# A change to a kernel

A Trainium2 kernel in Tile. Each change is traced through the code before it is run; then its result is given, and at the end why.

## The inputs

From the reference program:

~~~python
D_MODEL = 1024
BATCH = 1
SEQ = 512
DEPTH = 2
HEAD_DIM = 64
D_RNN = D_MODEL // 2
H_RNN = D_RNN // HEAD_DIM
RNN_BLOCK = D_RNN // H_RNN
CONV_W = 4
RG_C = 8.0
H_FOX = (D_MODEL // 2) // HEAD_DIM
FOX_W = H_FOX * HEAD_DIM
H_SB = D_MODEL // HEAD_DIM
SB_W = H_SB * HEAD_DIM
D_FF = 11 * D_MODEL // 4
Q_BLOCK = 128
RMS_EPS = 1e-6
N_EVEN = (DEPTH + 1) // 2
N_ODD = DEPTH // 2
HY_IN = 2 * D_RNN + 3 * FOX_W + H_FOX
HY_MIX = D_RNN + FOX_W
kernel_name = "hybrid_rglru_fox_stickbreak_macaron"
_drawn_inputs = setup_inputs
def setup_inputs(seed: int = 0) -> dict:
    key = jax.random.key(seed)
    ks = jax.random.split(key, 20)
    f32 = jnp.float32
    def nrm(k, shape, fan_in):
        return jax.random.normal(k, shape, f32) * (fan_in ** -0.5)
    a0 = jax.random.uniform(ks[9], (N_EVEN, D_RNN), f32, 0.9, 0.999)
    return {
        "x": jax.random.normal(ks[0], (BATCH, SEQ, D_MODEL), f32),
        "ffn_norm": 1.0 + 0.05 * jax.random.normal(ks[1], (DEPTH, 2, D_MODEL), f32),
        "ffn_w_in": nrm(ks[2], (DEPTH, 2, D_MODEL, 2 * D_FF), D_MODEL),
        "ffn_w_out": nrm(ks[3], (DEPTH, 2, D_FF, D_MODEL), D_FF),
        "mix_norm": 1.0 + 0.05 * jax.random.normal(ks[4], (DEPTH, D_MODEL), f32),
        "hy_w_in": nrm(ks[5], (N_EVEN, D_MODEL, HY_IN), D_MODEL),
        "rg_conv_w": nrm(ks[6], (N_EVEN, CONV_W, D_RNN), CONV_W),
        "rg_conv_b": 0.02 * jax.random.normal(ks[7], (N_EVEN, D_RNN), f32),
        "rg_gate_w": nrm(ks[8], (N_EVEN, 2, H_RNN, RNN_BLOCK, RNN_BLOCK), RNN_BLOCK),
        "rg_gate_b": 0.02 * jax.random.normal(ks[10], (N_EVEN, 2, D_RNN), f32),
        "rg_lambda": jnp.log(a0) - jnp.log1p(-a0),
        "fox_fgate_b": jax.random.uniform(ks[11], (N_EVEN, H_FOX), f32, 1.0, 4.0),
        "fox_qk_norm": 1.0 + 0.05 * jax.random.normal(ks[12], (N_EVEN, 2, HEAD_DIM), f32),
        "hy_w_out": nrm(ks[13], (N_EVEN, HY_MIX, D_MODEL), HY_MIX),
        "sb_w_qkv": nrm(ks[14], (N_ODD, D_MODEL, 3 * SB_W), D_MODEL),
        "sb_w_out": nrm(ks[15], (N_ODD, SB_W, D_MODEL), SB_W),
    }
def setup_inputs(seed=0):
    import zlib
    import numpy as np
    out = dict(_drawn_inputs(seed))
    spreads = {}
    factors = {'rg_conv_b': 2.729, 'rg_gate_b': 28.57, 'fox_qk_norm': 4.743}
    for name, (base, spread) in spreads.items():
        noise = np.random.default_rng([zlib.crc32(name.encode()), seed]).standard_normal(out[name].shape)
        drawn = base * np.exp(spread * noise) if base else spread * noise
        out[name] = __import__('jax').numpy.asarray(drawn.astype(out[name].dtype))
    for name, factor in factors.items():
        out[name] = (out[name] * factor).astype(out[name].dtype)
    return out
~~~

## The kernel

This version passes the check below.

~~~python
from contextlib import ExitStack
import numpy as np
import concourse.bass as bass
import concourse.tile as tile
from concourse import mybir
from concourse._compat import with_exitstack
from concourse.masks import make_identity
F32 = mybir.dt.float32
F32R = mybir.dt.float32r
AF = mybir.ActivationFunctionType
ALU = mybir.AluOpType
AX = mybir.AxisListType
P = 128
S = 512
D = 1024
KT = D // P
DFF = 2816
NF = DFF // P
NB = S // P
HD = 64
H_FOX = 8
H_SB = 16
EPS = 1e-6
NEG = -1.0e30
PSUM = bass.MemoryType.PSUM
G0 = 0
CW0 = 48
CB0 = 64
GB0 = 68
LA0 = 76
QK0 = 80
FB0 = 82
NPAR = 83
@with_exitstack
def kernel_body(ctx: ExitStack, tc: tile.TileContext, x, par, ffn_in, ffn_out,
                      hy_ug, hy_qkv, hy_f, rg_w, hy_out, sb_qk, sb_v, sb_out, out):
    nc = tc.nc
    V, A, G, T, SY = nc.vector, nc.scalar, nc.gpsimd, nc.tensor, nc.sync
    const = ctx.enter_context(tc.tile_pool(name="const", bufs=1))
    state = ctx.enter_context(tc.tile_pool(name="state", bufs=1))
    wp = ctx.enter_context(tc.tile_pool(name="wp", bufs=1))
    ps = ctx.enter_context(tc.tile_pool(name="ps", bufs=1, space=PSUM))
    def psum(tag, bufs):
        return ps.tile([P, S], F32, tag=tag, bufs=bufs, name=tag)
    def pmm():
        return psum("mm", 4)
    par_sb = const.tile([P, NPAR], F32, name="par_sb")
    SY.dma_start(out=par_sb, in_=par)
    def pcol(c):
        return par_sb[:, c:c + 1]
    ident = const.tile([P, P], F32, name="ident")
    make_identity(nc, ident)
    identr = const.tile([P, P], F32R, name="identr")
    V.tensor_copy(out=identr, in_=ident)
    mhalf = const.tile([P, 16], F32, name="mhalf")
    V.memset(mhalf, -0.5)
    ones = const.tile([P, 1], F32, name="ones")
    V.memset(ones, 1.0)
    zero = const.tile([P, 1], F32, name="zero")
    V.memset(zero, 0.0)
    mask_c = const.tile([P, P], F32R, name="mask_c")
    mask_s = const.tile([P, P], F32R, name="mask_s")
    xT = [state.tile([P, S], F32, name=f"x{k}") for k in range(KT)]
    xh = [None] * KT
    xl = [None] * KT
    def split(src, n, name, between=None):
        raw = wp.tile([P, D], F32, tag="raw", bufs=3, name="raw_" + name)
        hi = wp.tile([P, D], F32R, tag="hi", bufs=4, name="hi_" + name)
        lo = wp.tile([P, D], F32R, tag="lo", bufs=4, name="lo_" + name)
        step = n if between is None else n // len(between)
        for i, c in enumerate(range(0, n, step)):
            cs = slice(c, c + step)
            SY.dma_start(out=raw[:, cs], in_=src[:, cs])
            if between is not None:
                between[i]()
            A.copy(out=hi[:, cs], in_=raw[:, cs])
            V.tensor_tensor(out=lo[:, cs], in0=raw[:, cs], in1=hi[:, cs].bitcast(F32), op=ALU.subtract)
        return hi, lo
    def mm3(pt, pairs, start=True):
        n = len(pairs)
        for i, ((ah, al), (bh, bl)) in enumerate(pairs):
            T.matmul(out=pt, lhsT=ah, rhs=bh, start=(start and i == 0), stop=False)
            T.matmul(out=pt, lhsT=ah, rhs=bl, start=False, stop=False)
            T.matmul(out=pt, lhsT=al, rhs=bh, start=False, stop=(i == n - 1))
    def cols(w, k, c0=0, n=P, width=P):
        return tuple(t[:, k * width + c0:k * width + c0 + n] for t in w)
    acc = [None]
    def prep(k, g, first=False):
        sq = state.tile([P, S], F32, tag="sq", bufs=1, name="sq")
        if first:
            G.tensor_tensor(out=sq, in0=xT[k], in1=xT[k], op=ALU.mult)
        else:
            A.activation(out=sq, in_=xT[k], func=AF.Square)
        xh[k] = state.tile([P, S], F32R, tag=f"xh{k}", name=f"xh{k}")
        xl[k] = state.tile([P, S], F32R, tag=f"xl{k}", name=f"xl{k}")
        gc = pcol(G0 + g * KT + k)
        A.activation(out=xh[k], in_=xT[k], func=AF.Identity, scale=gc)
        V.scalar_tensor_tensor(out=xl[k], in0=xT[k], scalar=gc, in1=xh[k].bitcast(F32),
                               op0=ALU.mult, op1=ALU.subtract)
        if k == 0:
            acc[0] = state.tile([P, S], F32, tag="acc", bufs=1, name="acc")
            G.tensor_copy(out=acc[0], in_=sq)
        else:
            (V if first else G).tensor_tensor(out=acc[0], in0=acc[0], in1=sq, op=ALU.add)
    def rstd(need_bcast=True):
        pt = psum("t", 2)
        for tb in range(NB):
            T.matmul(out=pt[:, tb:tb + 1], lhsT=acc[0][:, tb * P:(tb + 1) * P], rhs=ones,
                     start=True, stop=True)
        rt = state.tile([P, NB], F32, tag="rt", bufs=2, name="rt")
        V.tensor_scalar(out=rt, in0=pt[:, :NB], scalar1=1.0 / D, scalar2=EPS, op0=ALU.mult, op1=ALU.add)
        G.tensor_tensor(out=rt, in0=rt, in1=mhalf[:, :NB], op=ALU.pow)
        pb = psum("t", 2)
        for tb in range(NB):
            T.transpose(out=pb[:, tb * P:(tb + 1) * P], in_=rt[:, tb:tb + 1].broadcast_to([P, P]),
                        identity=ident)
        rb = state.tile([P, S], F32, tag="rb", bufs=1, name="rb")
        A.copy(out=rb, in_=pb)
        return rt, rb
    def xp(k, sl=slice(None)):
        return (xh[k][:, sl], xl[k][:, sl])
    def proj(w, pt):
        mm3(pt, [(cols(w, k), xp(k)) for k in range(KT)])
    def ffn(f, g_next, last=False, between=None):
        with ExitStack() as es:
            gp = es.enter_context(tc.tile_pool(name=f"ffn{f}", bufs=1))
            gh, gl = [], []
            rb = None
            for j in range(NF):
                pa, pb = pmm(), pmm()
                proj(split(ffn_in[f, j, 0], D, "wa", between if j == 0 else None), pa)
                if j == 0:
                    _, rb = rstd()
                proj(split(ffn_in[f, j, 1], D, "wb"), pb)
                a = gp.tile([P, S], F32, tag="a", bufs=2, name="a")
                b = gp.tile([P, S], F32, tag="b", bufs=2, name="b")
                V.tensor_tensor(out=a, in0=pa, in1=rb, op=ALU.mult)
                A.activation(out=a, in_=a, func=AF.Silu)
                V.tensor_tensor(out=b, in0=pb, in1=rb, op=ALU.mult)
                V.tensor_tensor(out=b, in0=b, in1=a, op=ALU.mult)
                h = gp.tile([P, S], F32R, name=f"gh{j}")
                l = gp.tile([P, S], F32R, name=f"gl{j}")
                A.copy(out=h, in_=b)
                V.tensor_tensor(out=l, in0=b, in1=h.bitcast(F32), op=ALU.subtract)
                gh.append(h)
                gl.append(l)
                if f == 0 and j == 3:
                    channel_consts()
            for d in range(KT):
                po = pmm()
                pairs = []
                for c in range(0, NF, KT):
                    n = min(KT, NF - c)
                    w = split(ffn_out[f, d, :, c * P:(c + n) * P], n * P, "wo")
                    pairs += [(cols(w, k), (gh[c + k], gl[c + k])) for k in range(n)]
                mm3(po, pairs)
                V.scalar_tensor_tensor(out=xT[d], in0=po, scalar=0.5, in1=xT[d], op0=ALU.mult, op1=ALU.add)
                if last:
                    SY.dma_start(out=out[d], in_=xT[d])
                else:
                    prep(d, g_next)
    kap = const.tile([P, 4], F32, name="kap")
    gq = const.tile([P, 2], F32, name="gq")
    def channel_consts():
        t4 = [const.tile([P, 4], F32, name=f"t4{i}") for i in range(4)]
        la = par_sb[:, LA0:LA0 + 4]
        A.activation(out=t4[0], in_=la, func=AF.Abs)
        A.activation(out=t4[1], in_=t4[0], func=AF.Sigmoid)
        A.activation(out=kap, in_=t4[0], func=AF.Sigmoid, scale=-1.0)
        log1p_exp(t4[1], kap, t4[2], t4[3])
        V.tensor_scalar(out=t4[0], in0=la, scalar1=-1.0, scalar2=0.0, op0=ALU.mult, op1=ALU.max)
        V.tensor_tensor(out=kap, in0=kap, in1=t4[0], op=ALU.add)
        V.tensor_scalar(out=kap, in0=kap, scalar1=-4.0, scalar2=None, op0=ALU.mult)
        V.tensor_scalar(out=gq[:, 0:1], in0=pcol(QK0), scalar1=HD ** -0.5, scalar2=None, op0=ALU.mult)
        V.tensor_copy(out=gq[:, 1:2], in_=pcol(QK0 + 1))
    def log1p_exp(sp, sm, ww, pp):
        V.tensor_scalar(out=sp, in0=sp, scalar1=1.0, scalar2=None, op0=ALU.add)
        V.reciprocal(out=sp, in_=sp)
        V.tensor_tensor(out=sm, in0=sm, in1=sp, op=ALU.mult)
        V.tensor_tensor(out=ww, in0=sm, in1=sm, op=ALU.mult)
        V.tensor_scalar(out=pp, in0=ww, scalar1=1.0 / 17.0, scalar2=None, op0=ALU.mult)
        for q in range(15, 2, -2):
            V.scalar_tensor_tensor(out=pp, in0=pp, scalar=1.0 / q, in1=ww, op0=ALU.add, op1=ALU.mult)
        V.scalar_tensor_tensor(out=sm, in0=pp, scalar=1.0, in1=sm, op0=ALU.add, op1=ALU.mult)
        V.tensor_scalar(out=sm, in0=sm, scalar1=2.0, scalar2=None, op0=ALU.mult)
    def hybrid(g_next):
        with ExitStack() as es:
            mp = es.enter_context(tc.tile_pool(name="hy", bufs=1))
            def wk(name, dt=F32):
                return mp.tile([P, S + 4], dt, tag="wk", bufs=10, name=name)
            rt = rb = None
            y = []
            def y_tile():
                return tuple(mp.tile([P, S], F32R, tag="y", bufs=16, name="y") for _ in range(2))
            wg = []
            def gate_weights():
                raw = wp.tile([P, 2, 4, P], F32, tag="raw", bufs=3, name="wg_raw")
                G.memset(raw, 0.0)
                for hb in range(2):
                    sl = slice(hb * HD, (hb + 1) * HD)
                    SY.dma_start(out=raw[sl, :, :, sl], in_=rg_w[hb])
                wg.extend(mp.tile([P, 2, 4, P], F32R, tag=f"t{c}1", name=f"wg{c}") for c in "hl")
                A.copy(out=wg[0], in_=raw)
                V.tensor_tensor(out=wg[1], in0=raw, in1=wg[0].bitcast(F32), op=ALU.subtract)
            def rnn_in(i):
                nonlocal rt, rb
                pu = pmm()
                proj(split(hy_ug[i], D, "wu"), pu)
                if i == 0:
                    rt, rb = rstd()
                pg = pmm()
                proj(split(hy_ug[4 + i], D, "wgt"), pg)
                u = wk("u")
                G.memset(u[:, 0:3], 0.0)
                V.tensor_tensor(out=u[:, 3:3 + S], in0=pu, in1=rb, op=ALU.mult)
                gs = wk("gs")[:, :S]
                V.tensor_tensor(out=gs, in0=pg, in1=rb, op=ALU.mult)
                return u, gs
            def rnn_conv(i, u):
                xc = wk("xc")[:, :S]
                A.activation(out=xc, in_=u[:, 3:3 + S], func=AF.Identity, scale=pcol(CW0 + 4 * i + 3),
                             bias=pcol(CB0 + i))
                for j in range(3):
                    V.scalar_tensor_tensor(out=xc, in0=u[:, j:j + S], scalar=pcol(CW0 + 4 * i + j), in1=xc,
                                           op0=ALU.mult, op1=ALU.add)
                ch = wk("ch", F32R)[:, :S]
                cl = wk("cl", F32R)[:, :S]
                A.copy(out=ch, in_=xc)
                V.tensor_tensor(out=cl, in0=xc, in1=ch.bitcast(F32), op=ALU.subtract)
                return xc, ch, cl
            def rnn_gelu(gs):
                ge = wk("ge")[:, :S]
                A.activation(out=ge, in_=gs, func=AF.Square)
                V.tensor_scalar(out=ge, in0=ge, scalar1=0.044715, scalar2=1.0, op0=ALU.mult, op1=ALU.add)
                V.tensor_tensor(out=ge, in0=ge, in1=gs, op=ALU.mult)
                A.activation(out=ge, in_=ge, func=AF.Sigmoid, scale=2.0 * (2.0 / np.pi) ** 0.5)
                V.tensor_tensor(out=ge, in0=ge, in1=gs, op=ALU.mult)
                return ge
            def rnn_rec(i, xc, ch, cl, ge):
                pr, pi = pmm(), pmm()
                for g, pt in ((0, pr), (1, pi)):
                    mm3(pt, [((wg[0][:, g, i], wg[1][:, g, i]), (ch, cl))])
                r = wk("r")[:, :S]
                ig = wk("ig")[:, :S]
                A.activation(out=r, in_=pr, func=AF.Sigmoid, bias=pcol(GB0 + i))
                A.activation(out=ig, in_=pi, func=AF.Sigmoid, bias=pcol(GB0 + 4 + i))
                A.activation(out=r, in_=r, func=AF.Tanh, scale=kap[:, i:i + 1])
                V.tensor_tensor(out=ig, in0=ig, in1=xc, op=ALU.mult)
                rec = wk("rec")[:, :S]
                a = wk("dec")[:, :S]
                V.tensor_scalar(out=rec, in0=r, scalar1=-1.0, scalar2=1.0, op0=ALU.mult, op1=ALU.add)
                V.reciprocal(out=rec, in_=rec)
                V.scalar_tensor_tensor(out=a, in0=r, scalar=1.0, in1=rec, op0=ALU.add, op1=ALU.mult)
                A.activation(out=r, in_=r, func=AF.Sqrt, scale=-4.0)
                V.tensor_tensor(out=ig, in0=ig, in1=rec, op=ALU.mult)
                V.tensor_tensor(out=r, in0=r, in1=ig, op=ALU.mult)
                V.tensor_tensor_scan(out=rec, data0=a, data1=r, initial=0.0, op0=ALU.mult, op1=ALU.add)
                V.tensor_tensor(out=rec, in0=rec, in1=ge, op=ALU.mult)
                yh, yl = y_tile()
                A.copy(out=yh, in_=rec)
                V.tensor_tensor(out=yl, in0=rec, in1=yh.bitcast(F32), op=ALU.subtract)
                y.append((yh, yl))
            R2 = P
            ncs = mp.tile([R2, S], F32R, name="ncs")
            sel = mp.tile([R2, H_FOX], F32R, name="sel")
            msel = mp.tile([R2, H_FOX], F32R, name="msel")
            def forget():
                n = H_FOX
                w = split(hy_f, KT * n, "wf")
                pf = pmm()
                mm3(pf[:n], [(cols(w, k, 0, n, n), xp(k)) for k in range(KT)])
                xf = wk("xf")[:n, :S]
                V.tensor_tensor(out=xf, in0=pf[:n], in1=rb[:n], op=ALU.mult)
                A.activation(out=xf, in_=xf, func=AF.Identity, bias=par_sb[:n, FB0:FB0 + 1])
                pc = psum("t", 2)
                for tb in range(NB):
                    T.transpose(out=pc[:, tb * n:(tb + 1) * n], in_=xf[:, tb * P:(tb + 1) * P],
                                identity=ident[:n, :n])
                w5 = wk("f5")
                ft, sp, sm, ww, pp = (w5[:, 32 * q:32 * q + 32] for q in range(5))
                V.tensor_copy(out=ft, in_=pc[:, :NB * n])
                A.activation(out=sp, in_=ft, func=AF.Abs)
                A.activation(out=sm, in_=sp, func=AF.Sigmoid, scale=-1.0)
                A.activation(out=sp, in_=sp, func=AF.Sigmoid)
                log1p_exp(sp, sm, ww, pp)
                V.tensor_scalar(out=ft, in0=ft, scalar1=-1.0, scalar2=0.0, op0=ALU.mult, op1=ALU.max)
                nl = wk("nl")[:, :NB * R2].rearrange("p (b r) -> p b r", r=R2)
                G.memset(nl, 0.0)
                for o in (0, 32):
                    V.tensor_tensor(out=nl[:, :, o:o + n], in0=ft.rearrange("p (b r) -> p b r", r=n),
                                    in1=sm.rearrange("p (b r) -> p b r", r=n), op=ALU.add)
                pn = psum("t", 2)
                for tb in range(NB):
                    T.transpose(out=pn[:R2, tb * P:(tb + 1) * P], in_=nl[:, tb], identity=ident)
                nf = wk("nf")[:R2, :S]
                V.tensor_tensor_scan(out=nf, data0=ones[:R2].broadcast_to([R2, S]), data1=pn[:R2], initial=0.0,
                                     op0=ALU.mult, op1=ALU.add)
                A.copy(out=ncs, in_=nf)
                V.tensor_tensor(out=ncs[32:64], in0=nf[32:64], in1=ncs[32:64].bitcast(F32), op=ALU.subtract)
                G.memset(sel.bitcast(F32), 0.0)
                for o in (0, 32):
                    V.tensor_copy(out=sel[o:o + n], in_=ident[o:o + n, o:o + n])
                V.tensor_scalar(out=msel, in0=sel.bitcast(F32), scalar1=-1.0, scalar2=None, op0=ALU.mult)
            qT, kT, vv = {}, {}, {}
            def tok_proj(w, tb):
                pt = pmm()
                mm3(pt[:, :256], [(xp(k, slice(tb * P, (tb + 1) * P)), cols(w[k // 4], k % 4, 0, 256, 256))
                                  for k in range(KT)])
                return pt[:, :256]
            def heads(t):
                return t.rearrange("p (h e) -> p h e", e=HD)
            def qk_unit(half, which, dst):
                w = [split(hy_qkv[which, half, c], D, "wqk") for c in range(2)]
                ptr = [psum("t", 2) for _ in range(2)]
                for tb in range(NB):
                    pt = tok_proj(w, tb)
                    t = wk("q")
                    q, sq = t[:, :256], t[:, 256:512]
                    rc = rt[:, tb:tb + 1]
                    A.activation(out=sq, in_=pt, func=AF.Square, scale=rc)
                    ss = mp.tile([P, 4], F32, tag="ss", bufs=4, name="ss")
                    V.tensor_reduce(out=ss, in_=heads(sq), axis=AX.X, op=ALU.add)
                    V.tensor_scalar(out=ss, in0=ss, scalar1=1.0 / HD, scalar2=EPS, op0=ALU.mult, op1=ALU.add)
                    G.tensor_tensor(out=ss, in0=ss, in1=mhalf[:, :4], op=ALU.pow)
                    V.tensor_scalar(out=ss, in0=ss, scalar1=rc, scalar2=None, op0=ALU.mult)
                    V.tensor_tensor(out=heads(q), in0=heads(pt), in1=ss.unsqueeze(2).broadcast_to([P, 4, HD]),
                                    op=ALU.mult)
                    for pr in range(2):
                        T.transpose(out=ptr[pr][:, tb * P:(tb + 1) * P], in_=q[:, pr * P:(pr + 1) * P],
                                    identity=ident)
                for pr in range(2):
                    h = mp.tile([P, S], F32R, tag=f"{dst[0]}h", bufs=3, name="qkh")
                    l = mp.tile([P, S], F32R, tag=f"{dst[0]}l", bufs=3, name="qkl")
                    g = gq[:, which:which + 1]
                    A.activation(out=h, in_=ptr[pr], func=AF.Identity, scale=g)
                    V.scalar_tensor_tensor(out=l, in0=ptr[pr], scalar=g, in1=h.bitcast(F32),
                                           op0=ALU.mult, op1=ALU.subtract)
                    dst[1][2 * half + pr] = (h, l)
            def v_unit(half):
                w = [split(hy_qkv[2, half, c], D, "wv") for c in range(2)]
                for tb in range(NB):
                    pt = tok_proj(w, tb)
                    h = mp.tile([P, 256], F32R, name=f"vh{half}{tb}")
                    l = mp.tile([P, 256], F32R, name=f"vl{half}{tb}")
                    A.activation(out=h, in_=pt, func=AF.Identity, scale=rt[:, tb:tb + 1])
                    V.scalar_tensor_tensor(out=l, in0=pt, scalar=rt[:, tb:tb + 1], in1=h.bitcast(F32),
                                           op0=ALU.mult, op1=ALU.subtract)
                    vv[half, tb] = (h, l)
            def fox_pair(p):
                yp = y_tile()
                y.append(yp)
                for hb in range(2):
                    h = 2 * p + hb
                    hs = slice(hb * HD, (hb + 1) * HD)
                    def score(b, n):
                        sp = psum("s", 2)
                        bs = slice(b * P, n)
                        q, k = qT[p], kT[p]
                        T.matmul(out=sp[:, :n], lhsT=sel[:, h:h + 1].broadcast_to([R2, P]), rhs=ncs[:, :n],
                                 start=True, stop=False)
                        T.matmul(out=sp[:, :n], lhsT=ncs[:, bs], rhs=msel[:, h:h + 1].broadcast_to([R2, n]),
                                 start=False, stop=False)
                        T.matmul(out=sp[:, bs], lhsT=identr, rhs=mask_c, start=False, stop=False,
                                 skip_group_check=True)
                        mm3(sp[:, :n], [((q[0][hs, bs], q[1][hs, bs]), (k[0][hs, :n], k[1][hs, :n]))], False)
                        sc = wk("sc")[:, :n]
                        m = mp.tile([P, 2], F32, tag="m", bufs=4, name="m")
                        V.tensor_reduce(out=m[:, 0:1], in_=sp[:, :n], axis=AX.X, op=ALU.max, negate=True)
                        A.activation(out=sc, in_=sp[:, :n], func=AF.Exp, bias=m[:, 0:1], accum_out=m[:, 1:2])
                        V.reciprocal(out=m[:, 1:2], in_=m[:, 1:2])
                        A.activation(out=sc, in_=sc, func=AF.Identity, scale=m[:, 1:2])
                        return sc
                    weigh(mp, score, lambda kb: tuple(t[:, (p % 2) * P:(p % 2 + 1) * P] for t in vv[p // 2, kb]),
                          yp, hs)
            def out_proj(c, fin):
                for dq in range(4):
                    w = split(hy_out[c, dq], D, "who")
                    for dd in range(2):
                        d = 2 * dq + dd
                        po = pmm()
                        mm3(po, [(cols(w, k, dd * P, P, 256), y[4 * c + k]) for k in range(4)])
                        V.tensor_tensor(out=xT[d], in0=po, in1=xT[d], op=ALU.add)
                        if fin:
                            prep(d, g_next)
            st = {}
            def r_in(i):
                st[i] = rnn_in(i)
            def r_conv(i):
                u, gs = st[i]
                st[i] = rnn_conv(i, u) + (rnn_gelu(gs),)
            def r_rec(i):
                rnn_rec(i, *st.pop(i))
            r_in(0)
            forget()
            gate_weights()
            r_conv(0)
            r_in(1)
            r_rec(0)
            r_conv(1)
            r_in(2)
            r_rec(1)
            r_conv(2)
            r_in(3)
            r_rec(2)
            r_conv(3)
            qk_unit(0, 0, ("q", qT))
            r_rec(3)
            qk_unit(0, 1, ("k", kT))
            v_unit(0)
            fox_pair(0)
            qk_unit(1, 0, ("q", qT))
            qk_unit(1, 1, ("k", kT))
            fox_pair(1)
            v_unit(1)
            fox_pair(2)
            fox_pair(3)
            out_proj(0, False)
            out_proj(1, True)
    def weigh(mp, score, v_of, yp, hs, pt_bufs=1):
        po = pmm()
        for half in range(2):
            nk = 2 * half + 2
            th = mp.tile([P, nk, 256], F32R, tag=f"th{half}", bufs=pt_bufs, name="th")
            tl = mp.tile([P, nk, 256], F32R, tag=f"tl{half}", bufs=pt_bufs, name="tl")
            for b in (2 * half, 2 * half + 1):
                n = (b + 1) * P
                w = score(b, n)
                pt = psum("t", 2)
                for kb in range(b + 1):
                    T.transpose(out=pt[:, kb * P:(kb + 1) * P], in_=w[:, kb * P:(kb + 1) * P], identity=ident)
                cs = slice((b % 2) * P, (b % 2 + 1) * P)
                ptv = pt.rearrange("p (k q) -> p k q", q=P)[:, :b + 1]
                A.copy(out=th[:, :b + 1, cs], in_=ptv)
                V.tensor_tensor(out=tl[:, :b + 1, cs], in0=ptv, in1=th[:, :b + 1, cs].bitcast(F32),
                                op=ALU.subtract)
            q0 = half * 256
            n_mm = 3 * nk
            i = 0
            for kb in range(nk):
                vh, vl = v_of(kb)
                o = P if kb == nk - 1 else 0
                for l, r in ((vh, th), (vh, tl), (vl, th)):
                    T.matmul(out=po[:, q0 + o:q0 + 256], lhsT=l, rhs=r[:, kb, o:], start=(i == 0),
                             stop=(i == n_mm - 1), skip_group_check=True)
                    i += 1
        A.copy(out=yp[0][hs], in_=po[hs])
        V.tensor_tensor(out=yp[1][hs], in0=po[hs], in1=yp[0][hs].bitcast(F32), op=ALU.subtract)
    def stick(g_next):
        with ExitStack() as es:
            mp = es.enter_context(tc.tile_pool(name="sb", bufs=1))
            def wk(name, dt=F32):
                return mp.tile([P, S + 4], dt, tag="wk", bufs=11, name=name)
            y = []
            rt = rb = None
            rs = mp.tile([P, 2, NB], F32, name="rs")
            qk = {}
            vv = {}
            def qk_tile(p):
                nonlocal rt, rb
                for j in range(2):
                    pt = pmm()
                    proj(split(sb_qk[p, j], D, "wqk"), pt)
                    if rb is None:
                        rt, rb = rstd()
                        V.tensor_scalar(out=rs[:, 0], in0=rt, scalar1=HD ** -0.5, scalar2=None, op0=ALU.mult)
                        V.tensor_scalar(out=rs[:, 1], in0=rt, scalar1=-HD ** -0.5, scalar2=None, op0=ALU.mult)
                    h = mp.tile([P, S], F32R, tag=f"qk{j}h", bufs=2, name="qkh")
                    l = mp.tile([P, S], F32R, tag=f"qk{j}l", bufs=2, name="qkl")
                    t = pt
                    if j == 1:
                        t = wk("qk")[:, :S]
                        V.tensor_tensor(out=t, in0=pt, in1=rb, op=ALU.mult)
                    A.copy(out=h, in_=t)
                    V.tensor_tensor(out=l, in0=t, in1=h.bitcast(F32), op=ALU.subtract)
                    qk[p, j] = (h, l)
            def v_unit(q):
                w = [split(sb_v[q, c], D, "wv") for c in range(2)]
                for tb in range(NB):
                    pt = pmm()
                    mm3(pt[:, :256], [(xp(k, slice(tb * P, (tb + 1) * P)), cols(w[k // 4], k % 4, 0, 256, 256))
                                      for k in range(KT)])
                    h = mp.tile([P, 256], F32R, tag=f"vh{tb}", bufs=2, name="vh")
                    l = mp.tile([P, 256], F32R, tag=f"vl{tb}", bufs=2, name="vl")
                    A.activation(out=h, in_=pt[:, :256], func=AF.Identity, scale=rt[:, tb:tb + 1])
                    V.scalar_tensor_tensor(out=l, in0=pt[:, :256], scalar=rt[:, tb:tb + 1], in1=h.bitcast(F32),
                                           op0=ALU.mult, op1=ALU.subtract)
                    vv[q, tb] = (h, l)
            def sb_pair(p):
                yp = tuple(mp.tile([P, S], F32R, name=f"y{p}{c}") for c in "hl")
                y.append(yp)
                for hb in range(2):
                    hs = slice(hb * HD, (hb + 1) * HD)
                    def score(b, n):
                        sp = psum("s", 2)
                        bs = slice(b * P, n)
                        q, k = qk[p, 0], qk[p, 1]
                        mm3(sp[:, :n], [((q[0][hs, bs], q[1][hs, bs]), (k[0][hs, :n], k[1][hs, :n]))])
                        T.matmul(out=sp[:, bs], lhsT=identr, rhs=mask_s, start=False, stop=True,
                                 skip_group_check=True)
                        be = wk("be")[:, :n]
                        nb = wk("nb")[:, :n]
                        c = wk("c")
                        A.activation(out=nb, in_=sp[:, :n], func=AF.Sigmoid, scale=rs[:, 1, b:b + 1])
                        A.activation(out=be, in_=sp[:, :n], func=AF.Sigmoid, scale=rs[:, 0, b:b + 1])
                        G.memset(c[:, n:n + 1], 1.0)
                        V.tensor_tensor_scan(out=c[:, 0:n][:, ::-1], data0=nb[:, ::-1],
                                             data1=zero.broadcast_to([P, n]), initial=1.0,
                                             op0=ALU.mult, op1=ALU.add)
                        V.tensor_tensor(out=be, in0=be, in1=c[:, 1:n + 1], op=ALU.mult)
                        return be
                    weigh(mp, score, lambda kb: tuple(t[:, (p % 2) * P:(p % 2 + 1) * P] for t in vv[p // 2, kb]),
                          yp, hs)
            qk_tile(0)
            v_unit(0)
            for p in range(8):
                if p < 7:
                    qk_tile(p + 1)
                if p % 2 == 0 and p < 6:
                    v_unit(p // 2 + 1)
                sb_pair(p)
            for d in range(KT):
                w = split(sb_out[d], D, "wso")
                po = pmm()
                mm3(po, [(cols(w, k), y[k]) for k in range(KT)])
                V.tensor_tensor(out=xT[d], in0=po, in1=xT[d], op=ALU.add)
                prep(d, g_next)
    def load_x(k0):
        def go():
            for k in (k0, k0 + 1):
                SY.dma_start(out=xT[k], in_=x[k])
                prep(k, 0, first=True)
        return go
    for m, op in ((mask_c, ALU.is_ge), (mask_s, ALU.is_gt)):
        mf = state.tile([P, S], F32, tag="sq", bufs=1, name="mf")[:, :P]
        G.memset(mf, 0.0)
        G.affine_select(out=mf, in_=mf, pattern=[[-1, P]], compare_op=op, fill=NEG, base=0, channel_multiplier=1)
        V.tensor_copy(out=m, in_=mf)
    ffn(0, 4, between=[load_x(k) for k in range(0, KT, 2)])
    hybrid(1)
    ffn(1, 2)
    ffn(2, 5)
    stick(3)
    ffn(3, None, last=True)
def _layout(i):
    c = np.ascontiguousarray
    x = c(i["x"][0].T).reshape(KT, P, S)
    par = np.zeros((P, NPAR), np.float32)
    norms = [i["ffn_norm"][0, 0], i["ffn_norm"][0, 1], i["ffn_norm"][1, 0], i["ffn_norm"][1, 1],
             i["mix_norm"][0], i["mix_norm"][1]]
    for n, g in enumerate(norms):
        par[:, G0 + n * KT:G0 + (n + 1) * KT] = g.reshape(KT, P).T
    par[:, CW0:CW0 + 16] = i["rg_conv_w"][0].reshape(4, 4, P).transpose(2, 1, 0).reshape(P, 16)
    par[:, CB0:CB0 + 4] = i["rg_conv_b"][0].reshape(4, P).T
    par[:, GB0:GB0 + 8] = i["rg_gate_b"][0].reshape(8, P).T
    par[:, LA0:LA0 + 4] = i["rg_lambda"][0].reshape(4, P).T
    qk = i["fox_qk_norm"][0]
    par[:, QK0:QK0 + 2] = np.concatenate([qk, qk], axis=1).T
    par[:H_FOX, FB0] = i["fox_fgate_b"][0]
    w = i["ffn_w_in"].reshape(4, KT, P, 2, NF, P)
    ffn_in = c(w.transpose(0, 4, 3, 2, 1, 5)).reshape(4, NF, 2, P, D)
    w = i["ffn_w_out"].reshape(4, NF, P, KT, P)
    ffn_out = c(w.transpose(0, 3, 2, 1, 4)).reshape(4, KT, P, DFF)
    w = i["hy_w_in"][0]
    hy_ug = c(w[:, :1024].reshape(KT, P, 8, P).transpose(2, 1, 0, 3)).reshape(8, P, D)
    hy_qkv = c(w[:, 1024:2560].reshape(2, 4, P, 3, 2, 256).transpose(3, 4, 0, 2, 1, 5)).reshape(3, 2, 2, P, D)
    hy_f = c(w[:, 2560:].reshape(KT, P, H_FOX).transpose(1, 0, 2)).reshape(P, KT * H_FOX)
    rg_w = c(i["rg_gate_w"][0].reshape(2, 4, 2, HD, HD).transpose(2, 3, 0, 1, 4))
    hy_out = c(i["hy_w_out"][0].reshape(2, 4, P, 4, 256).transpose(0, 3, 2, 1, 4)).reshape(2, 4, P, D)
    w = i["sb_w_qkv"][0]
    sb_qk = c(w[:, :2048].reshape(KT, P, 2, 8, P).transpose(3, 2, 1, 0, 4)).reshape(8, 2, P, D)
    sb_v = c(w[:, 2048:].reshape(2, 4, P, 4, 256).transpose(3, 0, 2, 1, 4)).reshape(4, 2, P, D)
    sb_out = c(i["sb_w_out"][0].reshape(KT, P, KT, P).transpose(2, 1, 0, 3)).reshape(KT, P, D)
    return [x, par, ffn_in, ffn_out, hy_ug, hy_qkv, hy_f, rg_w, hy_out, sb_qk, sb_v, sb_out]
def kernel(**inputs):
    import concourse.bacc as _bacc
    from concourse.bass_utils import run_bass_kernel_spmd as _run
    nc = _bacc.Bacc("TRN2", target_bir_lowering=False, num_devices=1)
    arrays, args = {}, []
    for n, a in enumerate(_layout({k: np.asarray(v) for k, v in inputs.items()})):
        arrays[f"in_{n}_dram"] = a
        args.append(nc.dram_tensor(f"in_{n}_dram", a.shape, mybir.dt.from_np(a.dtype), kind="ExternalInput").ap())
    args.append(nc.dram_tensor("out_0_dram", (KT, P, S), F32, kind="ExternalOutput").ap())
    with tile.TileContext(nc, schedule_with_timeline_sim=True) as tc:
        kernel_body(tc, *args)
    r = _run(nc, [arrays], core_ids=[0])
    got = r.results[0]["out_0_dram"]
    return np.ascontiguousarray(got.reshape(D, S).T).reshape(1, S, D)
~~~

## The check

Each version is built for the chip and then run in the instruction-level simulator with its race detector on. The run must end, and the outputs must be finite and agree with the reference within bounds. A version can fail by a data race, a semaphore race, a deadlock, NaN or inf, wrong values, a read of memory that it has not written, or a refusal by the build. The simulator fills memory that was never written with NaN and refuses most reads of bytes that still belong to an earlier tile. Tile gives a tile its slot at its first write; tiles of one tag take their slots in the order in which the code first writes them, while other ready work may be reordered; a deadlock over slots is found when the kernel is built.

## Change 1, to the kernel above

~~~diff
--- before.py
+++ after.py
@@ -160,6 +160,10 @@
                 else:
                     prep(d, g_next)
     kap = const.tile([P, 4], F32, name="kap")
+    hkap = const.tile([P, 4], F32, name="hkap")
+    hgb = const.tile([P, 8], F32, name="hgb")
+    half = const.tile([P, 1], F32, name="half")
+    V.memset(half, 0.5)
     gq = const.tile([P, 2], F32, name="gq")
     def channel_consts():
         t4 = [const.tile([P, 4], F32, name=f"t4{i}") for i in range(4)]
@@ -171,6 +175,8 @@
         V.tensor_scalar(out=t4[0], in0=la, scalar1=-1.0, scalar2=0.0, op0=ALU.mult, op1=ALU.max)
         V.tensor_tensor(out=kap, in0=kap, in1=t4[0], op=ALU.add)
         V.tensor_scalar(out=kap, in0=kap, scalar1=-4.0, scalar2=None, op0=ALU.mult)
+        V.tensor_scalar(out=hkap, in0=kap, scalar1=0.5, scalar2=None, op0=ALU.mult)
+        V.tensor_scalar(out=hgb, in0=par_sb[:, GB0:GB0 + 8], scalar1=0.5, scalar2=None, op0=ALU.mult)
         V.tensor_scalar(out=gq[:, 0:1], in0=pcol(QK0), scalar1=HD ** -0.5, scalar2=None, op0=ALU.mult)
         V.tensor_copy(out=gq[:, 1:2], in_=pcol(QK0 + 1))
     def log1p_exp(sp, sm, ww, pp):
@@ -189,7 +195,6 @@
             def wk(name, dt=F32):
                 return mp.tile([P, S + 4], dt, tag="wk", bufs=10, name=name)
             rt = rb = None
-            y = []
             def y_tile():
                 return tuple(mp.tile([P, S], F32R, tag="y", bufs=16, name="y") for _ in range(2))
             wg = []
@@ -199,7 +204,7 @@
                 for hb in range(2):
                     sl = slice(hb * HD, (hb + 1) * HD)
                     SY.dma_start(out=raw[sl, :, :, sl], in_=rg_w[hb])
-                wg.extend(mp.tile([P, 2, 4, P], F32R, tag=f"t{c}1", name=f"wg{c}") for c in "hl")
+                wg.extend(mp.tile([P, 2, 4, P], F32R, name=f"wg{c}") for c in "hl")
                 A.copy(out=wg[0], in_=raw)
                 V.tensor_tensor(out=wg[1], in0=raw, in1=wg[0].bitcast(F32), op=ALU.subtract)
             def rnn_in(i):
@@ -231,35 +236,39 @@
             def rnn_gelu(gs):
                 ge = wk("ge")[:, :S]
                 A.activation(out=ge, in_=gs, func=AF.Square)
-                V.tensor_scalar(out=ge, in0=ge, scalar1=0.044715, scalar2=1.0, op0=ALU.mult, op1=ALU.add)
+                A.activation(out=ge, in_=ge, func=AF.Identity, scale=0.044715, bias=ones)
                 V.tensor_tensor(out=ge, in0=ge, in1=gs, op=ALU.mult)
-                A.activation(out=ge, in_=ge, func=AF.Sigmoid, scale=2.0 * (2.0 / np.pi) ** 0.5)
-                V.tensor_tensor(out=ge, in0=ge, in1=gs, op=ALU.mult)
+                A.activation(out=ge, in_=ge, func=AF.Tanh, scale=(2.0 / np.pi) ** 0.5)
+                V.scalar_tensor_tensor(out=ge, in0=ge, scalar=1.0, in1=gs, op0=ALU.add, op1=ALU.mult)
                 return ge
             def rnn_rec(i, xc, ch, cl, ge):
                 pr, pi = pmm(), pmm()
                 for g, pt in ((0, pr), (1, pi)):
                     mm3(pt, [((wg[0][:, g, i], wg[1][:, g, i]), (ch, cl))])
-                r = wk("r")[:, :S]
+                t = wk("t")[:, :S]
                 ig = wk("ig")[:, :S]
-                A.activation(out=r, in_=pr, func=AF.Sigmoid, bias=pcol(GB0 + i))
-                A.activation(out=ig, in_=pi, func=AF.Sigmoid, bias=pcol(GB0 + 4 + i))
-                A.activation(out=r, in_=r, func=AF.Tanh, scale=kap[:, i:i + 1])
-                V.tensor_tensor(out=ig, in0=ig, in1=xc, op=ALU.mult)
-                rec = wk("rec")[:, :S]
-                a = wk("dec")[:, :S]
-                V.tensor_scalar(out=rec, in0=r, scalar1=-1.0, scalar2=1.0, op0=ALU.mult, op1=ALU.add)
-                V.reciprocal(out=rec, in_=rec)
-                V.scalar_tensor_tensor(out=a, in0=r, scalar=1.0, in1=rec, op0=ALU.add, op1=ALU.mult)
-                A.activation(out=r, in_=r, func=AF.Sqrt, scale=-4.0)
-                V.tensor_tensor(out=ig, in0=ig, in1=rec, op=ALU.mult)
-                V.tensor_tensor(out=r, in0=r, in1=ig, op=ALU.mult)
-                V.tensor_tensor_scan(out=rec, data0=a, data1=r, initial=0.0, op0=ALU.mult, op1=ALU.add)
-                V.tensor_tensor(out=rec, in0=rec, in1=ge, op=ALU.mult)
+                b = wk("b")[:, :S]
+                o = wk("o")[:, :S]
+                kc, hc = kap[:, i:i + 1], hkap[:, i:i + 1]
+                A.activation(out=o, in_=pr, func=AF.Tanh, bias=hgb[:, i:i + 1], scale=0.5)
+                A.activation(out=ig, in_=pi, func=AF.Tanh, bias=hgb[:, 4 + i:5 + i], scale=0.5)
+                A.activation(out=t, in_=o, func=AF.Tanh, scale=hc, bias=hc)
+                A.activation(out=b, in_=o, func=AF.Exp, scale=kc, bias=kc)
+                V.scalar_tensor_tensor(out=ig, in0=ig, scalar=1.0, in1=xc, op0=ALU.add, op1=ALU.mult)
+                A.activation(out=b, in_=b, func=AF.Identity, bias=ones)
+                A.activation(out=o, in_=t, func=AF.Identity, scale=-0.5, bias=half)
+                V.tensor_tensor(out=o, in0=o, in1=b, op=ALU.mult)
+                V.scalar_tensor_tensor(out=b, in0=o, scalar=2.0, in1=b, op0=ALU.subtract, op1=ALU.mult)
+                V.tensor_scalar(out=o, in0=b, scalar1=-1.0, scalar2=-1.0, op0=ALU.mult, op1=ALU.add)
+                A.activation(out=t, in_=t, func=AF.Sqrt, scale=-1.0 / 16.0)
+                V.scalar_tensor_tensor(out=ig, in0=ig, scalar=-1.0, in1=b, op0=ALU.mult, op1=ALU.mult)
+                V.tensor_tensor(out=t, in0=t, in1=ig, op=ALU.mult)
+                V.tensor_tensor_scan(out=b, data0=o, data1=t, initial=0.0, op0=ALU.mult, op1=ALU.add)
+                V.tensor_tensor(out=b, in0=b, in1=ge, op=ALU.mult)
                 yh, yl = y_tile()
-                A.copy(out=yh, in_=rec)
-                V.tensor_tensor(out=yl, in0=rec, in1=yh.bitcast(F32), op=ALU.subtract)
-                y.append((yh, yl))
+                A.copy(out=yh, in_=b)
+                V.tensor_tensor(out=yl, in0=b, in1=yh.bitcast(F32), op=ALU.subtract)
+                return yh, yl
             R2 = P
             ncs = mp.tile([R2, S], F32R, name="ncs")
             sel = mp.tile([R2, H_FOX], F32R, name="sel")
@@ -340,15 +349,14 @@
                 w = [split(hy_qkv[2, half, c], D, "wv") for c in range(2)]
                 for tb in range(NB):
                     pt = tok_proj(w, tb)
-                    h = mp.tile([P, 256], F32R, name=f"vh{half}{tb}")
-                    l = mp.tile([P, 256], F32R, name=f"vl{half}{tb}")
+                    h = mp.tile([P, 256], F32R, tag=f"vh{tb}", name="vh")
+                    l = mp.tile([P, 256], F32R, tag=f"vl{tb}", name="vl")
                     A.activation(out=h, in_=pt, func=AF.Identity, scale=rt[:, tb:tb + 1])
                     V.scalar_tensor_tensor(out=l, in0=pt, scalar=rt[:, tb:tb + 1], in1=h.bitcast(F32),
                                            op0=ALU.mult, op1=ALU.subtract)
                     vv[half, tb] = (h, l)
             def fox_pair(p):
-                yp = y_tile()
-                y.append(yp)
+                yp = y_fox[p] = y_tile()
                 for hb in range(2):
                     h = 2 * p + hb
                     hs = slice(hb * HD, (hb + 1) * HD)
@@ -372,50 +380,49 @@
                         return sc
                     weigh(mp, score, lambda kb: tuple(t[:, (p % 2) * P:(p % 2 + 1) * P] for t in vv[p // 2, kb]),
                           yp, hs)
-            def out_proj(c, fin):
+            def out_proj(c, y, fin):
                 for dq in range(4):
                     w = split(hy_out[c, dq], D, "who")
                     for dd in range(2):
                         d = 2 * dq + dd
                         po = pmm()
-                        mm3(po, [(cols(w, k, dd * P, P, 256), y[4 * c + k]) for k in range(4)])
+                        mm3(po, [(cols(w, k, dd * P, P, 256), y[k]) for k in range(4)])
                         V.tensor_tensor(out=xT[d], in0=po, in1=xT[d], op=ALU.add)
                         if fin:
                             prep(d, g_next)
             st = {}
-            def r_in(i):
-                st[i] = rnn_in(i)
             def r_conv(i):
                 u, gs = st[i]
                 st[i] = rnn_conv(i, u) + (rnn_gelu(gs),)
             def r_rec(i):
-                rnn_rec(i, *st.pop(i))
-            r_in(0)
+                y_rnn[i] = rnn_rec(i, *st.pop(i))
+            y_rnn, y_fox = {}, {}
+            st[0] = rnn_in(0)
             forget()
             gate_weights()
+            qk_unit(0, 0, ("q", qT))
             r_conv(0)
-            r_in(1)
+            qk_unit(0, 1, ("k", kT))
             r_rec(0)
+            v_unit(0)
+            st[1] = rnn_in(1)
+            fox_pair(0)
             r_conv(1)
-            r_in(2)
+            qk_unit(1, 0, ("q", qT))
             r_rec(1)
-            r_conv(2)
-            r_in(3)
-            r_rec(2)
-            r_conv(3)
-            qk_unit(0, 0, ("q", qT))
-            r_rec(3)
-            qk_unit(0, 1, ("k", kT))
-            v_unit(0)
-            fox_pair(0)
-            qk_unit(1, 0, ("q", qT))
             qk_unit(1, 1, ("k", kT))
             fox_pair(1)
+            st[2] = rnn_in(2)
             v_unit(1)
+            r_conv(2)
+            r_rec(2)
             fox_pair(2)
+            st[3] = rnn_in(3)
+            r_conv(3)
+            r_rec(3)
             fox_pair(3)
-            out_proj(0, False)
-            out_proj(1, True)
+            out_proj(0, y_rnn, False)
+            out_proj(1, y_fox, True)
     def weigh(mp, score, v_of, yp, hs, pt_bufs=1):
         po = pmm()
         for half in range(2):
~~~

### Trace

1. Hunks in order.
 - Const pool: adds `hkap` [P,4], `hgb` [P,8], `half` [P,1]; `half` gets a memset.
 - `channel_consts`: two more writes, `hkap = 0.5*kap` and `hgb = 0.5*par_sb[:, 68:76]`.
 - `hybrid`: the list `y` is removed.
 - `gate_weights`: the `wg` tiles leave tags `th1`/`tl1` for their own names `wgh`/`wgl`.
 - `rnn_gelu`: a ScalarE affine, then Tanh in place of Sigmoid.
 - `rnn_rec`: new arithmetic on wk tiles `t`, `ig`, `b`, `o`; it returns its y pair.
 - `v_unit`: tags `vh{tb}`/`vl{tb}`, one buffer each, shared by both halves.
 - `fox_pair` and `out_proj`: dicts `y_fox` and `y_rnn`.
 - The schedule interleaves RNN and attention units.

2. Names. Does `bias=half` in `rnn_rec` reach the const tile? `half` is a parameter of `qk_unit` and `v_unit` and a loop variable of `weigh`, each local there; `hybrid` itself never assigns it. The closure therefore finds kernel_body's tile. `y_rnn, y_fox = {}, {}` runs before the first `r_rec` or `fox_pair`. `fox_pair` assigns the item `y_fox[p]` and not the name, so it stays a closure variable. `out_proj` reads `y[k]` for k = 0..3, and both dicts hold keys 0..3 by then.

3. Who writes the new constants? `V.memset(half, 0.5)` precedes everything. `hkap` and `hgb` are written in `channel_consts`, called at `f == 0 and j == 3`, after kap's final multiply by -4. Their first reads are in `r_rec(0)`, in `hybrid`, later in program order, and Tile tracks the dependence. `hgb[:, 4 + i:5 + i]` at i=3 is column 7, the last. These are written and in bounds.

4. Recurrence algebra. Let z be the r preactivation.
 - `o = tanh(0.5*pr + hgb) = tanh(z/2)`, so r = (1+o)/2.
 - `t = tanh(hc*o + hc) = tanh(kap*(1+o)/2) = tanh(kap*r)`, the old `r` after its Tanh.
 - `b = exp(kap*(1+o)) = exp(2*kap*r)`, the decay a, since (1+t)/(1-t) = exp(2*kap*r).
 - Then b = 1+a, and `o = (1-t)/2`, whose exact value is 1/(1+a).
 - `o = o*b` is about 1, and `b = (o - 2)*b = -(2-o)*b`, minus one Newton step for 1/((1-t)/2). So b = -2/(1-t).
 - `o = -b - 1 = 2/(1-t) - 1 = (1+t)/(1-t)`, the decay.
 The Exp table error, at most a few hundred ULP, is squared by the Newton step and vanishes.

5. Does the scan input have the right scale? The old input was sqrt(-4t) * sig * xc / (1-t) = 2*sqrt(-t)*sig*xc/(1-t). The new one: `ig = (tanh+1)*xc = 2*sig*xc`; `ig = -ig*b = 4*sig*xc/(1-t)`; `t = sqrt(-t/16) = sqrt(-t)/4`; the product is sqrt(-t)*sig*xc/(1-t). That is half the old value, and the scan is linear from 0, so its output is half as well. Something must restore a factor of 2; step 6 looks for it.

6. `rnn_gelu`. The inner polynomial is still (1 + 0.044715 gs²)*gs, now with scale immediate and `bias=ones`. Old: gs*sigmoid(2c*v) = gs*(1+tanh(c*v))/2. New: `(tanh(c*v) + 1)*gs`, twice that. `b = b*ge` therefore equals the old product exactly in scale: half times two.

7. NaN by sqrt of a negative? kap is not positive and 1+o is not negative, so t <= 0 and `scale=-1/16` gives a nonnegative argument. The fma hc*o+hc cannot change sign with |o| <= 1. The cancellation in 1+o matters only for strongly negative z, and then a is near 1 and the input small; at z=-6 the relative error is about 1e-5. No reciprocal remains here that could divide by zero.

8. In-place hazards. `o` is read by both `t` and `b` activations on ScalarE before `A.activation(out=o, in_=t ...)` overwrites it. `t` is read by that line before the Sqrt rewrites it. `b` is the scan output after `ig` has consumed it on VectorE; the scan reads `o` and `t` only. Same-engine read-after-write needs a semaphore according to the Trainium skill's VectorE page; Tile generates those from the tile accesses. `out=b, in1=b` is the same address range elementwise, not a partial overlap. All operands start at partition 0, so the two-quadrant hang does not arise.

9. Operand legality. `scale=hc, bias=hc` are [P,1] per-partition operands, a form the ScalarE page permits; `pr` and `pi` are PSUM reads by ScalarE. No GpSimd instruction touches PSUM here.

10. Space, in bytes per partition, tiles rounded to 32.
 - const: 2720 before, +96 = 2816.
 - state: xT 16384, xh and xl 32768, sq, acc and rb 6144, rt 64 = 55360.
 - wp: 11*4096 = 45056.
 - hy before: wk 10*2080 = 20800; y 32768; ncs and sels 2112; q/k 12*2048 = 24576; ss and m 256; v 16*1024 = 16384; th/tl 12288; sum 109184.
 - hy after: v 8192 (-8192), wg +8192, again 109184.
 Total 212416 against about 208 KiB. It fits with about 400 left, and the growth is only 96.

11. Slots of wk, 10 buffers. First trip: `rnn_in(0)` leaves u, gs live; `forget` adds at most xf, f5, nl, nf (6). `qk_unit(0,0)` adds q tiles one after another. `r_conv(0)` adds xc, ch, cl, ge (6 live), then 4 remain; `qk_unit(0,1)` adds q; `r_rec(0)` adds four, 8 live. Middle: u(1), gs(1) stay live across `fox_pair(0)`, whose `sc` tiles each end at their transposes. Would long-lived u block the eight `sc`? Slots come from a free pool, so eight others circulate. Last trip, i=3: 2, 6, 8 live, then `fox_pair(3)`. No claim waits on a later instruction.

12. Slots of v, one buffer. `v_unit(1)` reuses `vh0..3`; readers of half 0 are `fox_pair(0)` and `fox_pair(1)`, both earlier in code. `fox_pair(2)` and `(3)` read `vv[1, kb]`. No cycle and no stale read.

13. Slots of q/k, three buffers. Half 0 takes two; half 1 needs two more, the fourth waiting for pair 0. `qk_unit(1,0)` and `qk_unit(1,1)` both follow `fox_pair(0)`, which ends pair 0. That closes it.

14. `wg` was on the slot of `th1`, and `r_rec(1..3)` now read it after `weigh` has written `th1`. Separate tags are what keep that from being a cycle; the change supplies them. y: 8 pairs are 16 tiles in 16 slots.

15. PSUM. mm has 4, t 2, s 2 banks. `qk_unit` holds both t banks with no rstd or weigh inside; `weigh` holds one mm and nothing else takes mm within it; `rnn_rec` takes two. `rb`, `xh`, `xl` are read by `rnn_in(3)` before `out_proj(1, y_fox, True)` calls `prep`, which rewrites xh/xl. `forget` still comes after `rnn_in(0)`, which sets rt and rb.

16. Weighing. No fault was found. The riskiest new accesses are the late reads of `wg` and the shared v slots, closed by `name=f"wg{c}"` and by `fox_pair(1)` standing before `v_unit(1)`; the scale is closed by the doubled `ge`. Remaining doubt is the narrow space margin and slot order in wk. The forecast is a pass.

Verdict before the run: it passes the check (chance of passing: 92 in 100).

### Result

The version passed the check.

## Why change 1 passed

A near version deadlocked:

~~~text
DeadlockException: Deadlock detected!
Tile hi_wu_4069 (needed by I-4072, InstTensorCopy from kernel.py::76) is waiting for a slot of tag 'hi' of pool 'wp' (bufs=4); all of that tag's slots are held by hi_wqk_3513, hi_wqk_3519, hi_wqk_3706, hi_wqk_3712.
Tile raw_wv_4140 (needed by I-4143, InstDMACopy from kernel.py::73) is waiting for a slot of tag 'raw' of pool 'wp' (bufs=3); all of that tag's slots are held by raw_wgt_4099, raw_wu_4068, raw_wv_4134.
Tile th_3343 (needed by I-3362, InstTensorCopy from kernel.py::440) is waiting for a slot of tag 'th1' of pool 'hy' (bufs=1); all of that tag's slots are held by wgh_2728.
[cut]
~~~

From that version to this one:

~~~diff
--- before.py
+++ after.py
@@ -205,5 +205,5 @@
                     sl = slice(hb * HD, (hb + 1) * HD)
                     SY.dma_start(out=raw[sl, :, :, sl], in_=rg_w[hb])
-                wg.extend(mp.tile([P, 2, 4, P], F32R, tag=f"t{c}1", name=f"wg{c}") for c in "hl")
+                wg.extend(mp.tile([P, 2, 4, P], F32R, name=f"wg{c}") for c in "hl")
                 A.copy(out=wg[0], in_=raw)
                 V.tensor_tensor(out=wg[1], in0=raw, in1=wg[0].bitcast(F32), op=ALU.subtract)
@@ -350,6 +350,6 @@
                 for tb in range(NB):
                     pt = tok_proj(w, tb)
-                    h = mp.tile([P, 256], F32R, name=f"vh{half}{tb}")
-                    l = mp.tile([P, 256], F32R, name=f"vl{half}{tb}")
+                    h = mp.tile([P, 256], F32R, tag=f"vh{tb}", name="vh")
+                    l = mp.tile([P, 256], F32R, tag=f"vl{tb}", name="vl")
                     A.activation(out=h, in_=pt, func=AF.Identity, scale=rt[:, tb:tb + 1])
                     V.scalar_tensor_tensor(out=l, in0=pt, scalar=rt[:, tb:tb + 1], in1=h.bitcast(F32),
~~~

The schedule now runs `fox_pair(0)` between `r_rec(0)` and `r_rec(1)`. The gate weights `wg` are read by all four `r_rec` calls, while `weigh` first writes `th1` inside `fox_pair(0)`.

The near version still put `wg` on `tag=f"t{c}1"`, a tag with one buffer. Its message says so: `th_3343` waits for tag `th1`, "all of that tag's slots are held by wgh_2728". `wgh` is released only after `r_rec(3)`, which the code places after that write.

The other printed waits likely close the loop. `hi_wu_4069` is likely the weight tile of `rnn_in(2)`. The four `hi_wqk` holders are likely the half-1 `qk_unit` weights. Those units follow `fox_pair(0)` in the code and first write tiles of its tags `mm`, `wk` and `t` after it does, so their matmuls likely wait behind its stalled `weigh`. The message is cut, so this chain is not printed in full.

`name=f"wg{c}"` without a tag gives the weights 8192 bytes of their own. `tag=f"vh{tb}"` and `tag=f"vl{tb}"` recover 8192 by sharing V between halves, which is safe because `fox_pair(1)` precedes `v_unit(1)`.

In the original kernel every `r_rec` preceded `fox_pair(0)`, so the shared `th1` slot was free in time. The deciding rule comes from the code and the message: a tile that must outlive another tile's first write cannot share a one-buffer tag with it.

On a chip. No chip run of this version is shown, and a pass in the simulator leaves that open.

The trace in hindsight. The forecast was right. Step 14 decided it: it names `wg` on the slot of `th1` and the reads in `r_rec(1..3)` after `weigh` has written there. Steps 10 and 12 support it: the pools recount to 212416 bytes against about 208 KiB, and the half-0 V readers end before `v_unit(1)`. The algebra of steps 4 to 6 recounts: the recurrence is halved and `ge` doubled. The pass settles, for the simulator, the space margin of about 400 bytes and the wk slot order that step 16 left open. None of the steps rested on left-out lines.

To carry over. When a reordering moves a tile's last reads past the first write of another tile on the same one-buffer tag, check that the tag was split, and add up whether the space for it was recovered from tiles whose readers truly end first.
